# A change to a kernel

A Trainium2 kernel in raw Bass. Each change is traced through the code before it is run; then its result is given, and at the end why.

## The inputs

From the reference program:

~~~python
D_MODEL = 1024
BATCH = 1
SEQ = 1024
DEPTH = 1
D_MIX = D_MODEL
HEAD_DIM = 64
N_Q_HEADS = 8
N_KV_HEADS = 2
Q_PER_KV = N_Q_HEADS // N_KV_HEADS
D_ATTN = N_Q_HEADS * HEAD_DIM
D_CONV = D_MIX - D_ATTN
CONV_WIDTH = 31
WINDOW = 128
BLOCK = 128
N_BUCKETS = 32
MAX_EXACT = N_BUCKETS // 2
MAX_DISTANCE = 128
D_FF = int(math.ceil(8 * D_MODEL / 3 / 256) * 256)
EPS = 1e-6
D_Q = N_Q_HEADS * HEAD_DIM
D_KV = N_KV_HEADS * HEAD_DIM
D_IN = D_Q + 2 * D_KV + 2 * D_CONV
CHUNK = 64
Q_BLOCK = 128
MEM_LEN = 256
MLA_HEADS = 4
MLA_Q_RANK = 256
MLA_KV_RANK = 128
MLA_NOPE = 64
MLA_ROPE = 32
MLA_V = 128
ROPE_THETA = 10000.0
FOX_HEADS = 4
FOX_DIM = 64
CHK_HEADS = 4
CHK_DIM = 64
CHK_LEFT = 8
BAND = (CHK_LEFT + 1) * CHUNK
REL_MAX = 128
REL_SIZE = (CHUNK - 1) + REL_MAX + 1
A_WIDTH = MLA_HEADS * MLA_V
B_WIDTH = FOX_HEADS * FOX_DIM
C_WIDTH = CHK_HEADS * CHK_DIM
MIX_WIDTH = A_WIDTH + B_WIDTH + C_WIDTH
IN_WIDTH = sum(IN_SIZES)
CROSS_HEADS = 4
CROSS_DIM = 128
def setup_inputs(seed=0):
    out = dict(first_inputs(seed))
    for name, value in second_inputs(seed + 1).items():
        if name != "x":
            out[name + "_2"] = value
    return out
def setup_inputs(seed=0):
    import zlib
    import numpy as np
    out = dict(_drawn_inputs(seed))
    spreads = {}
    factors = {'attn_sinks': 8.0,
     'q_norm_2': 6.653,
     'norm_cross_2': 8.0,
     'norm_mem_2': 8.0,
     'norm_ffn_2': 2.757}
    for name, (base, spread) in spreads.items():
        noise = np.random.default_rng([zlib.crc32(name.encode()), seed]).standard_normal(out[name].shape)
        drawn = base * np.exp(spread * noise) if base else spread * noise
        out[name] = jnp.asarray(drawn.astype(out[name].dtype))
    for name, factor in factors.items():
        out[name] = (out[name] * factor).astype(out[name].dtype)
    return out
~~~

## The kernel

This version passes the check below. Parts that the changes do not touch are left out, as marked.

~~~python
import math
from contextlib import ExitStack
import numpy as np
import concourse.bass as bass
from concourse import mybir
F32 = mybir.dt.float32
F32R = mybir.dt.float32r
ACT = mybir.ActivationFunctionType
ALU = mybir.AluOpType
AX = mybir.AxisListType
S = 1024
D = 1024
# ... lines 13 to 17 left out
NEG = -1e30
TAPS = 31
KB = 1024
RT = D ** -0.5
RING = 5
SCRATCH = 1024
class Signal:
    def __init__(self, port, sem, step=1):
        self.port, self.sem, self.step, self.n, self.at = port, sem, step, 0, {}
    def up(self, key):
        self.n += self.step
        self.at[key] = self.n
        if self.port is not None:
            self.port.newest = (self, key)
        return self.sem, self.step
# ... lines 33 to 41 left out
    def wait_ge(self, signal, key):
        if self.counting:
            return
        value = signal.at[key]
        if self.met.get(signal.sem.name, 0) < value:
            self.met[signal.sem.name] = value
            self.e.wait_ge(signal.sem, value)
# ... lines 49 to 54 left out
def constants():
    ident = np.eye(128, dtype=np.float32)
    q = np.arange(128)
    causal = np.where(q[None, :] <= q[:, None], 0.0, -NEG).astype(np.float32)
# ... lines 59 to 66 left out
def layouts(given):
    x = given["x"]
    turned = x.T.reshape(8, 128, S).transpose(1, 0, 2)
# ... lines 70 to 72 left out
    taps = per_channel.reshape(TAPS + 3, 4, 128).transpose(2, 1, 0)
    p, j = np.arange(128)[:, None], np.arange(256)[None, :]
    dist = 128 + p - j
    row = np.where((dist >= 0) & (dist < 128), bucket_of(np.maximum(dist, 0)), 32)
    near = np.concatenate([given["rel_bias"], np.full((1, 8), NEG, np.float32)], 0)[row].transpose(0, 2, 1)
    j = np.arange(640)[None, :]
    row = np.clip(512 + p - j, -63, 128) + 63
    row = np.where(((p < 64) & (j >= 576)) | ((p >= 64) & (j < 64)), 192, row)
# ... lines 81 to 88 left out
def weight_chunks(I, t2):
    plan, first = [], {}
    def cols(w, c0, nk=8, n=128):
        src = w[:, c0:c0 + n].rearrange("(k p) c -> p k c", p=128)
# ... lines 93 to 121 left out
        first[name] = len(plan)
# ... lines 123 to 128 left out
    w_in, w_in2, w_ckv = I["w_in"], I["w_in_2"][0], I["w_ckv_2"][0]
# ... lines 130 to 166 left out
        src = I["w_uq_2"][0][k * 128:(k + 1) * 128, :].rearrange("p (h c) -> p h c", h=4)
        for a, b, at in ((0, 96, 0), (80, 96, 96), (64, 80, 112)):
# ... lines 169 to 196 left out
def build(nc, ctx, I, out_dram):
# ... lines 198 to 205 left out
    def sb(name, shape, at, dt=F32):
# ... lines 207 to 209 left out
    P = ctx.enter_context(nc.psum_tensor("P", [128, 8, 512], F32))
    PF = P[:, :, :].rearrange("p b n -> p (b n)")
    stage = [sb(f"stage{i}", [128, 1024], off["stage"] + 4 * KB * i) for i in range(2)]
    WH = [sb(f"wh{i}", [128, 1024], off["wh"] + 4 * KB * i, F32R) for i in range(RING)]
    WL = [sb(f"wl{i}", [128, 1024], off["wl"] + 4 * KB * i, F32R) for i in range(RING)]
    WS = [sb(f"ws{i}", [128, 1024], off["wl"] + 4 * KB * i) for i in range(RING)]
    stage += [sb("stage2", [128, 1024], off["sg"]), big("stage3", [128, 1024], 72)]
    AH = sb("ah", [128, 8, 1024], off["ah"], F32R)
    AL = sb("al", [128, 8, 1024], off["al"], F32R)
    SG = [sb(f"sg{i}", [128, 512], off["sg"] + 2 * KB * i) for i in range(2)]
    at = off["small"]
# ... lines 221 to 225 left out
    ident, nhalf, epsc, sinks, nsink = (smalls[n] for n in ("ident", "nhalf", "epsc", "sinks", "nsink"))
    stats, causal, fbias, gx = (smalls[n] for n in ("stats", "causal", "fbias", "gx"))
    ra = smalls["ra"][:, :].rearrange("p (a b) -> p a b", a=2)
    PE, AC, DV, PL = Port(), Port(), Port(), Port()
    SP = Port()
    engines = (PE, AC, DV, PL)
    def signal(port, name, step=1):
        return Signal(port, ctx.enter_context(nc.semaphore(name)), step)
    def landing(name):
        return signal(None, name, 16)
    mm, tp, sc, pv = (signal(PE, "pe_" + n) for n in ("products", "transposes", "scores", "values"))
    wh, ah, cp, ex, sq, gl = (signal(AC, "act_" + n) for n in (
        "weight_hi", "rows_hi", "copies", "exps", "squares", "gates"))
    al, ev, xn, res, mx, sm, tap, zf, wd = (signal(DV, "dve_" + n) for n in (
        "rows_lo", "evacuated", "normed", "residual", "maxima", "small", "taps", "fills", "weight_lo"))
    wl, rs, ro, pz = (signal(PL, "pool_" + n) for n in ("weight_lo", "inverse_roots", "rope", "fills"))
    ws = signal(PL, "pool_weight_sums")
    su = signal(DV, "dve_weight_sums")
    tk = signal(DV, "dve_token_scaled")
    nb = signal(AC, "act_negated_biases")
    ep = signal(AC, "act_tap_products")
    pt = signal(PL, "pool_taps")
    nr = signal(PL, "pool_normalised")
    l_last = landing("l_last")
    l_const, l_misc, l_b1, l_b2, l_mem, l_kv, l_gout, l_nar, l_fb, l_rq, l_xkv = (landing("l_" + n) for n in (
        "const", "misc", "b1", "b2", "mem", "kv", "gout", "nar", "fb", "rq", "xkv"))
    l_gb, l_xr, l_h, l_ff = ([landing(f"l_{n}{i}") for i in range(2)] for n in ("gb", "xr", "h", "ff"))
    l_stage = [landing(f"l_stage{i}") for i in range(4)]
    l_raw = [landing(f"l_raw{i}") for i in range(12)]
    l_xd = [landing(f"l_xd{i}") for i in range(2)]
# ... lines 256 to 267 stand in the diff
                port.wait_ge(*other.stage_end[stage_name])
    h1, h2, h3, h4 = (nc.dram_tensor(n, (S, D), F32, kind="Internal").ap() for n in ("h1", "h2", "h3", "h4"))
    ff_dram = nc.dram_tensor("ff_rows", (HF, 128, 7 * 512), F32, kind="Internal").ap()
# ... lines 271 to 273 left out
    def col(at, n=1):
        return stats[:, at:at + n]
    def norm_cols(p, t):
        return [col(64 * (p % 2) + 8 * t + i) for i in range(8)]
    plan, first = weight_chunks(I, t2_dram)
    lows_by_dve = {*range(22), *range(first["chunk"], first["chunk"] + 4)}
    chunk_done = {}
# ... lines 281 to 322 left out
    def ring_free(port, user):
        for before in ring_before[user]:
            if before is not None and before[0] == "down":
                port.wait_ge(*down_done(*before[1:]))
            elif before is not None:
                name, i = before
                port.wait_ge(*(chunk_done.get(i, (mm, None)) if name is None else (mm, (name, UNITS[i]))))
# ... lines 330 to 335 left out
    def lows(n):
        return (wd if n in lows_by_dve else wl), n
# ... lines 338 to 346 left out
    def slot_free(port, n):
        before = slot_before[n]
        if before is not None:
# ... lines 350 to 354 left out
            else:
                port.wait_ge(*lows(before))
    def load_to(c):
        e = SP.e
        while loaded[0] < min(c + 1, len(plan)):
# ... lines 360 to 363 left out
            if down_name and 28 <= i < 39:
                SP.wait_ge(l_t2[(i - 28) % 2], (down_name, i - 28))
            for dst, src in plan[n][1]:
                e.dma_start(dst(stage[place(n)]), src).then_inc(*l_stage[place(n)].up(n))
            loaded[0] += 1
    def send_to(c):
        e = AC.e
        while sent[0] < min(c + 1, len(plan)):
            n = sent[0]
            if in_sevens(n)[0] is None and in_downs(n)[0] is None:
                AC.wait_ge(l_stage[place(n)], n)
                ring_free(AC, (None, n))
                e.activation(WH[n % RING][:, 0:plan[n][0]], stage[place(n)][:, 0:plan[n][0]], ACT.Copy).then_inc(*wh.up(n))
# ... lines 377 to 388 left out
    def low_by_dve_to(c):
        while lowered_by_dve[0] <= c:
            if lowered_by_dve[0] in lows_by_dve:
                low_half(DV, lowered_by_dve[0], wd)
            lowered_by_dve[0] += 1
# ... lines 394 to 397 left out
    def claim(b, sig, key):
        if b in held:
            PE.wait_ge(*held[b])
        held[b] = (sig, key)
    def mm3(out, lh, ll, rh, rl, start, stop, onto=False):
        e = PE.e
        e.matmul(out, lh, rh, start=start, stop=False, skip_group_check=onto)
        e.matmul(out, lh, rl, start=False, stop=False, skip_group_check=onto)
        return e.matmul(out, ll, rh, start=False, stop=stop, skip_group_check=onto)
# ... lines 407 to 416 left out
    def transposed_hi(n, key, banks, t, k0, free=()):
# ... lines 418 to 437 left out
    def columns_group(key, i, th, c, b, freed, rows, nk=8, last=1):
        claim(b, *freed)
        PE.wait_ge(*lows(c))
        wait_rows(PE, rows)
        W, w = WH[c % RING], WL[c % RING]
        for k in range(nk):
            ins = mm3(P[:, b, :], W[:, 128 * k:128 * k + 128], w[:, 128 * k:128 * k + 128],
                      AH[:, k, 512 * th:512 * th + 512], AL[:, k, 512 * th:512 * th + 512], k == 0, k == nk - 1)
        ins.then_inc(*mm.up((key, i, th)))
        if th == last:
            chunk_done[c] = (mm, (key, i, last))
# ... lines 449 to 453 left out
        W, w = WH[c % RING], WL[c % RING]
# ... lines 455 to 481 left out
    class Pass:
# ... lines 483 to 567 left out
        def freed(self, t):
# ... lines 569 to 610 left out
        kk, at = {"B11": (k, 0), "B21": (4 + k, 0), "B22": (4 + k, 512), "T1": (k, 512)}[op]
        return AH[:, kk, at:at + 512], AL[:, kk, at:at + 512]
    class PairedPass(Pass):
# ... lines 614 to 617 left out
        def part(self, op, u):
# ... lines 619 to 628 left out
        def whole(self, op, u):
# ... lines 630 to 682 left out
        def third_dve(self, u):
            t3 = self.whole("T3", u)
            DV.wait_ge(ev, (self.name, "T2", u))
            DV.e.tensor_tensor(t3, self.whole("T2", u), t3, ALU.subtract).then_inc(*ev.up((self.name, "T3", u)))
        def fourth_dve(self, u):
            t4 = self.whole("T4", u)
            DV.wait_ge(ev, (self.name, "T2", u))
            DV.e.tensor_tensor(t4, t4, self.whole("T2", u), ALU.subtract).then_inc(*ev.up((self.name, "T4", u)))
        def upper_act(self, op, u):
# ... lines 692 to 696 left out
            AC.e.activation(self.part(op, u)[0], self.whole(op, u), ACT.Copy).then_inc(*ah.up((self.name, op, u)))
        def lower_dve(self, op, u):
            hi, lo = self.part(op, u)
            DV.wait_ge(ah, (self.name, op, u))
            DV.e.tensor_tensor(lo, self.whole(op, u), hi.bitcast(F32), ALU.subtract).then_inc(
# ... lines 702 to 708 left out
    def rows_pe(ps, base, orders, slot, ready, last_turn=None):
        name, c = ps.name, base
        for j in range(2):
# ... lines 712 to 726 left out
            for p in range(0, body):
                PE.wait_ge(*lows(c + p // 2))
# ... lines 729 to 742 left out
            for t in range(NT):
                for p in range(body, len(ks)):
                    PE.wait_ge(*lows(c + p // 2))
# ... lines 746 to 778 left out
    x0 = [big(f"x0_{i}", [128, 1024], kb) for i, kb in enumerate((68.5, 72.5, 76.5, 80.5, 32))]
    xt = big("xt", [128, 8, 1024], 0)
    q1 = big("q1", [128, 4, 1024], 0)
# ... lines 782 to 791 left out
    hp_split = hp[:, :, :].rearrange("p c (two n) -> p c two n", two=2)
    acc_split = acc[:, :, :].rearrange("p c (two n) -> p c two n", two=2)
    SPLIT = (1, 3)
# ... lines 795 to 834 stand in the diff
        load_to(first["kvq"] + 4)
# ... lines 836 to 855 stand in the diff
        DV.wait_ge(l_gx, "gx")
        DV.wait_ge(ah, ("x", k, th))
        DV.e.scalar_tensor_tensor(AL[:, k, cs], xt[:, k, cs], gx[:, k:k + 1], AH[:, k, cs].bitcast(F32), ALU.mult,
                                  ALU.subtract).then_inc(*al.up(("x", k, th)))
    def first_piece_hi(part):
        AC.wait_ge(*((l_stage[0], 0) if part else (l_w0, "w0")))
        AC.e.activation(WH[0][:, 512 * part:512 * part + 512], stage[0][:, 512 * part:512 * part + 512],
                        ACT.Copy).then_inc(*wh.up(0 if part else "w0"))
    def first_piece_lo(part):
        ws = slice(512 * part, 512 * part + 512)
# ... lines 866 to 872 stand in the diff
        PE.wait_ge(rs, ("x", th))
        for t in range(4):
            ins = PE.e.transpose(P[:, ROOT_BANKS[th], 128 * t:128 * t + 128],
                                 col(80 + 4 * th + t).to_broadcast([128, 128]), ident[:, :])
        ins.then_inc(*tp.up(("x_roots", th)))
    def token_roots_dve(th):
# ... lines 879 to 914 stand in the diff
        PE.ends("u0")
        for c in range(2, 4):
            for th in range(2):
                for i in range(2):
                    u_unit(c, i, th)
        c = first["kvq"]
        for i, name in enumerate(KVQ):
            for th in range(2):
                columns_group(name, 0, th, c + i, KVQ_BANKS[name][th], (cp, (name, th)), [("x", 7, th)])
            if name == "q0":
                for g in range(2):
                    claim(g, cp, ("v1", g))
                    for th in range(2):
                        PE.wait_ge(cp, ("v", th))
                    for j in range(4):
                        t = 4 * g + j
                        ins = e.transpose(P[:, g, 128 * j:128 * j + 128], v1t[:, 128 * t:128 * t + 128], ident[:, :])
                    ins.then_inc(*tp.up(("v1", g)))
        PE.ends("q3")
    taps, last_tap, products, pool_taps = [], {}, [], []
    def in_turn(first, second):
        mixed, first, second = [], list(first), list(second)
        while first or second:
# ... lines 938 to 944 stand in the diff
                (name, c, 0) for name in ("rows", "edge", "first", "both")] + [("sum", c, j) for j in range(16)] + [("out", c, 0)])
        else:
            taps.extend(("whole", c, w) for w in range(SHARED))
    def split_tap(name, c, j):
        e = DV.e
        x_even, x_odd, y_even, y_odd = hp_split[:, c, 0, :], hp_split[:, c, 1, :], acc_split[:, c, 0, :], acc_split[:, c, 1, :]
        even, odd = (P[:, b, :] for b in TAP_BANKS)
# ... lines 952 to 956 left out
        if (name, j) in (("even", 0), ("odd", 1), ("whole", 0)):
# ... lines 958 to 960 left out
            DV.wait_ge(zf, "hp")
            if c > 1:
                DV.wait_ge(tap, ("out", 1, 0) if c == 2 else ("whole", 2, SHARED - 1))
# ... lines 964 to 994 left out
        elif name == "sum":
            part = (odd, even)[j % 2]
# ... lines 997 to 1001 left out
            if j == 1:
                ins = e.tensor_scalar(part, x_even[:, 1:513], w, None, ALU.mult)
            else:
                ins = e.scalar_tensor_tensor(y_odd if j == 14 else part, x_even[:, j:j + 512], w, part, ALU.mult,
                                             ALU.add if j else ALU.subtract)
        else:
            behind("sum")
            ins = e.tensor_tensor(y_odd, even, y_odd, ALU.add)
        ins.then_inc(*tap.up((name, c, j)))
# ... lines 1011 to 1018 stand in the diff
    ADDED = [(c, a, b, w) for c, a, b, w in PRODUCTS if (c, a, w) not in STARTS]
    ADDED_AT = {(c, a, w): k for k, (c, a, b, w) in enumerate(ADDED)}
    def some_products(n):
        e = AC.e
        while products and n > 0:
            c, a, b, w = products.pop(0)
            src, weight = hp[:, c, w + a:w + b], cwt[:, c, w:w + 1]
            if (c, a, w) in STARTS:
                for th in range(a // 512, b // 512):
                    AC.wait_ge(ev, ("u", c, th))
                AC.wait_ge(l_misc, "all")
                AC.wait_ge(zf, "hp")
                e.activation(acc[:, c, a:b], src, ACT.Identity, bias=cwt[:, c, 31:32], scale=weight).then_inc(
                    *ep.up((c, a, w)))
            else:
                k = ADDED_AT[c, a, w]
                for th in range(b // 512):
                    AC.wait_ge(ev, ("u", c, th))
                if k >= 2:
                    c2, a2, _, w2 = ADDED[k - 2]
                    AC.wait_ge(pt, (c2, a2, w2))
                e.activation(tap_products[k % 2][:, 0:b - a], src, ACT.Copy, scale=weight).then_inc(*ep.up((c, a, w)))
            n -= (b - a) / 512
    def pool_taps(c):
        for k, (c_, a, b, w) in enumerate(ADDED):
            if c_ == c:
                PL.wait_ge(ep, (c, a, w))
                if c:
                    PL.wait_ge(tap, ("whole", 2, SHARED - 1))
                if k:
                    c2, a2, _, w2 = ADDED[k - 1]
                    PL.wait_ge(pt, (c2, a2, w2))
                PL.e.tensor_tensor(acc[:, c, a:b], acc[:, c, a:b], tap_products[k % 2][:, 0:b - a], ALU.add).then_inc(
                    *pt.up((c, a, w)))
    def mixer1_act():
# ... lines 1054 to 1062 stand in the diff
        first_piece_hi(1)
        for k in range(4, 8):
# ... lines 1065 to 1088 stand in the diff
                send_to(2 * c + 2 + th)
                some_products(8)
        c = first["kvq"]
# ... lines 1092 to 1098 stand in the diff
                for g in range(2):
                    for s_ in range(2):
                        ins = e.activation(kp1[64 * s_:64 * s_ + 64, 2 * g + s_, cs], P[64 * g:64 * g + 64, b, :], ACT.Copy)
            elif name == "v":
                ins = e.activation(v1t[:, cs], P[:, b, :], ACT.Copy)
            else:
                ins = e.activation(q1[:, int(name[1]), cs], P[:, b, :], ACT.Copy, scale=-0.125)
            ins.then_inc(*cp.up((name, th)))
        send_to(c)
        for i, name in enumerate(KVQ):
            for th in range(2):
# ... lines 1110 to 1112 left out
                some_products(4)
            if name == "q0":
# ... lines 1115 to 1119 left out
                e.activation(b1[:, :, :], b1[:, :, :], ACT.Copy, scale=-1.0).then_inc(*nb.up("b1"))
        some_products(len(PRODUCTS))
        AC.ends("q3")
    def mixer1_dve():
# ... lines 1124 to 1129 stand in the diff
        for c in (0, 2):
            e.memset(hp[:, c, 0:30], 0.0)
# ... lines 1132 to 1153 stand in the diff
                                SG[th][:, :].rearrange("p (n two) -> p two n", two=2), ALU.mult).then_inc(*ev.up(("u", c, th)))
            else:
                e.tensor_tensor(hp[:, c, 30 + 512 * th:542 + 512 * th], P[:, u_bank(c, 1, th), :], SG[th][:, :],
                                ALU.mult).then_inc(*ev.up(("u", c, th)))
        first_piece_lo(0)
        for k in range(4):
            x_turned_lo(k, 0)
        first_piece_lo(1)
        for k in range(4, 8):
# ... lines 1163 to 1233 stand in the diff
    ML = sb("ml", [128, 8, 256], off["al"] + 16 * KB, F32R)
    mem_sq = sb("mem_sq", [128, 1024], off["ah"] + 16 * KB)
    memx = [sb(f"memx{i}", [128, 1024], off["ah"] + (24 + 4 * i) * KB) for i in range(2)]
    gmem = sb("gmem", [128, 1024], off["al"] + 24 * KB)
# ... lines 1238 to 1264 left out
        at = 128 + 24 * (n % 3)
        return [col(at + 8 * i, 8) for i in range(3)]
    def conv_cols(tb):
        at = 280 + 10 * (tb % 4)
# ... lines 1269 to 1271 left out
    def mem_loads():
        e = SP.e
        after(SP, "q3")
        for i in range(2):
            e.dma_start(memx[i][:, :], I["mem_2"][0][128 * i:128 * i + 128, :]).then_inc(*l_mem.up(("x", i)))
        e.dma_start(gmem[:, :], I["norm_mem_2"][0].partition_broadcast(128)).then_inc(*l_mem.up("all"))
# ... lines 1278 to 1282 left out
    def swa_pe():
# ... lines 1284 to 1298 left out
        def turns(i):
            W, b = swa_width(i), 3 + i % 2
            nb = W // 128
            claim(b, *((ev if swa_on_dve(i) else cp), ("swa_pt", i)))
            PE.wait_ge(nr, ("swa", i))
# ... lines 1304 to 1308 left out
        def values(i):
            n, g = swa[i]
            nb, b = swa_width(i) // 128, 5 + n % 2
            if g == 0:
                claim(b, al, (("swa", n), 0))
            PE.wait_ge(*((ev if swa_on_dve(i) else cp), ("swa_pt", i)))
            for gg in range(2):
                PE.wait_ge(cp, ("v1", gg))
            for kb in range(nb):
                for j in range(2):
                    ins = e.matmul(P[64 * j:64 * j + 64, b, 128 * g:128 * g + 128],
                                   v1[:, n + 1 - nb + kb, 64 * (g // 2):64 * (g // 2) + 64],
                                   pt1[i % 2][:, nb * j + kb, :], start=kb == 0, stop=kb == nb - 1)
            ins.then_inc(*pv.up(("swa", i)))
# ... lines 1323 to 1327 left out
        def conv_turn(tb):
            b = SWA_BANK["yc", tb]
            claim(b, cp, ("yc", tb))
            for c in range(4):
                PE.wait_ge(*((tap, ("out", c, 0)) if c in SPLIT else (pt, (2, 0, TAPS - 1))))
# ... lines 1333 to 1385 left out
    def swa_pt_view(i):
        nb = swa_width(i) // 128
        return pt1[i % 2][:, 0:2 * nb, :], P[:, 3 + i % 2, 0:256 * nb].rearrange("p (k c) -> p k c", c=128)
    def swa_act():
        e = AC.e
        def turned(i):
            if not swa_on_dve(i):
                AC.wait_ge(tp, ("swa", i))
                if i >= 2:
                    AC.wait_ge(pv, ("swa", i - 2))
                out, in_ = swa_pt_view(i)
                e.activation(out, in_, ACT.Copy).then_inc(*cp.up(("swa_pt", i)))
        def exps(i):
# ... lines 1399 to 1403 left out
            for j in range(2):
                ins = e.activation(s[:, j, 0:W + 1], s[:, j, 0:W + 1], ACT.Exp, bias=nm[:, 2 * g + j:2 * g + j + 1],
                                   scale=-1.0, accum_out=rsum[:, 2 * g + j:2 * g + j + 1])
            ins.then_inc(*ex.up(("swa", i)))
        for i in range(N1 + 4):
# ... lines 1409 to 1418 left out
            for tb in conv_step(i - 3):
# ... lines 1420 to 1422 left out
                e.activation(yc1[tb][:, :], yc1[tb][:, :], ACT.Identity, bias=conv_cols(tb)[4],
                             scale=conv_cols(tb)[3]).then_inc(*cp.up(("yn", tb)))
# ... lines 1425 to 1427 left out
            if i in (5, 6):
                k = i - 5
                AC.wait_ge(l_mem, "all")
                if k:
                    AC.wait_ge(rs, ("mem", 0))
                e.activation(mem_sq[:, :], memx[k][:, :], ACT.Square, scale=RT, accum_out=mem_cols(k)[0]).then_inc(
                    *sq.up(("mem", k)))
            if 8 <= i <= 11:
                k, g = (i - 8) // 2, i % 2
                AC.wait_ge(tp, ("mem", k, g))
                AC.wait_ge(rs, ("mem", 1))
# ... lines 1439 to 1452 left out
    def swa_dve():
        e = DV.e
        def turned(i):
            if swa_on_dve(i):
                DV.wait_ge(tp, ("swa", i))
                DV.wait_ge(pv, ("swa", i - 2))
                out, in_ = swa_pt_view(i)
                e.tensor_copy(out, in_).then_inc(*ev.up(("swa_pt", i)))
        def inverse_sums(i):
            n, g = swa[i]
            rsum, _, rden = swa_rows(n)
            DV.wait_ge(ex, ("swa", i))
            if i >= 12:
                DV.wait_ge(nr, ("swa", i - 12))
            e.reciprocal(rden[:, 2 * g:2 * g + 2], rsum[:, 2 * g:2 * g + 2]).then_inc(*sm.up(("swa_rden", i)))
        def maxima(i):
# ... lines 1469 to 1472 left out
            DV.wait_ge(nb, "b1")
            DV.wait_ge(sm, "nsink")
            if i in (2, 3):
                DV.wait_ge(pt, (2, 0, TAPS - 1))
            if i >= 4:
                DV.wait_ge(tp, ("swa", i - 4))
            elif i < 2:
                DV.wait_ge(tp, ("v1", 1))
            for j in range(2):
                ins = e.tensor_tensor_reduce(out=s[:, j, 1:W + 1], in0=P[:, b, 256 * j:256 * j + W],
                                             in1=b1[:, 2 * g + j, 256 - W:256], scale=1.0,
                                             scalar=nsink[:, 2 * g + j:2 * g + j + 1], op0=ALU.add, op1=ALU.min,
                                             accum_out=nm[:, 2 * g + j:2 * g + j + 1])
            ins.then_inc(*mx.up(("swa", i)))
        def conv_stat(tb):
            bs, mv = conv_cols(tb)[0:2]
            DV.wait_ge(cp, ("yc", tb))
# ... lines 1490 to 1499 stand in the diff
                low_by_dve_to(LOW_AT[i])
            if 9 <= i <= 12:
                k, g = (i - 9) // 2, (i - 9) % 2
# ... lines 1503 to 1509 left out
            if 3 <= i <= N1 + 2:
                turned(i - 3)
# ... lines 1512 to 1518 left out
            if i in (7, 8):
                k = i - 7
                DV.wait_ge(rs, ("mem", k))
# ... lines 1522 to 1530 left out
    def swa_pool():
# ... lines 1532 to 1539 left out
        def normalised(i):
# ... lines 1541 to 1543 left out
            PL.e.tensor_tensor(p, p, swa_rows(n)[2][:, 2 * g:2 * g + 2].unsqueeze(2).to_broadcast([128, 2, W]),
                               ALU.mult).then_inc(*nr.up(("swa", i)))
        PL.wait_ge(pt, (2, 0, TAPS - 1))
        for i in range(2):
            sink_column(i)
        for i in range(N1 + 4):
# ... lines 1550 to 1558 left out
            for tb in conv_step(i - 1):
                bs, mv, v, r, d = conv_cols(tb)
                inverse_rms(mv[:, 1:2], epsc[:, 0:1], v, r, ("yc", tb), (sm, ("mv", tb)))
                PL.wait_ge(rs, ("yc", tb))
# ... lines 1563 to 1580 left out
    def z_act(th, c):
        cs = slice(512 * th, 512 * th + 512)
# ... lines 1583 to 1587 left out
        AC.e.activation(ZS[c][:, :], P[:, LN_BANKS[th][c], :], ACT.Silu, bias=cwt[:, c, 33:34],
                        scale=cwt[:, c, 32:33]).then_inc(*gl.up(("z", th, c)))
        if not z_on_dve(th, c):
            AC.wait_ge(gl, ("z", th, c))
# ... lines 1592 to 1594 left out
    def z_dve(th, c):
        cs = slice(512 * th, 512 * th + 512)
        if z_on_dve(th, c):
            DV.wait_ge(gl, ("z", th, c))
# ... lines 1599 to 1612 left out
        for th in range(2):
# ... lines 1614 to 1635 left out
        for th in range(2):
# ... lines 1637 to 1650 left out
        for th in range(2):
# ... lines 1652 to 1684 left out
    class DownPass(Pass):
# ... lines 1686 to 1724 left out
        def sums_pool(self, t):
            if self.g_post is not None:
                s, v, _, _, r = norm_cols(self.p, t)[0:5]
                inverse_rms(s, epsc[:, 0:1], v, r, (self.name, "r1", t), (sq, (self.name, "row", t)))
        def residual_dve(self, t):
            e = DV.e
            x, landed = self.old_rows(t)
            row = CR[t][:, :]
# ... lines 1733 to 1767 left out
        def squares_pool(self, t):
            _, v0, _, _, _, s2, v2, r2 = norm_cols(self.p, t)
# ... lines 1770 to 1798 left out
    class LoadedPass(PairedPass):
# ... lines 1800 to 1820 left out
        def keep_act(self, t):
            self.began(AC)
            AC.wait_ge(ev, (self.name, "m0", t))
            AC.e.activation(self.xn_of(t)[:, 0:512], M0[t][:, :], ACT.Square, scale=RT,
                            accum_out=norm_cols(self.p, t)[0]).then_inc(*sq.up((self.name, "m0", t)))
# ... lines 1826 to 1939 left out
    CR = [big(f"cr{i}", [128, 1024], 16 + 4 * i) for i in range(NT)]
# ... lines 1941 to 1950 left out
    class Ffn:
# ... lines 1952 to 2044 left out
        def pe(self):
            T = self.turned
# ... lines 2047 to 2139 left out
        def act(self):
            T = self.turned
# ... lines 2142 to 2329 left out
        def dve(self):
            T = self.turned
# ... lines 2332 to 2558 left out
        def pool(self):
            T = self.turned
# ... lines 2561 to 2598 left out
        at = 326 + 8 * (i % 4)
        return col(at, 4), col(at + 4, 4)
    def head_cols(x):
        at = 358 + 2 * (x % 4)
# ... lines 2603 to 2752 left out
                    port.e.tensor_copy(dst, src).then_inc(*ev.up((self.kind, "pt", x, g)))
# ... lines 2754 to 2879 left out
    def token_group(key, base, per, width, bank, freed, rows, between=None, tiles=range(NT)):
# ... lines 2881 to 2915 left out
        for th in (1, 0):
# ... lines 2917 to 2992 left out
        for th in (1, 0):
# ... lines 2994 to 3007 left out
        turned = [big(f"pt2_{i}", [128, 5, 128], 57.5 + 2.5 * i) for i in range(2)] + [
            sb("pt2_2", [128, 5, 128], off["extra"])]
# ... lines 3010 to 3080 left out
        at = 378 + 6 * (t % 4)
# ... lines 3082 to 3103 left out
        cs = slice(512 * th, 512 * th + 512)
# ... lines 3105 to 3111 left out
        cs = slice(512 * th, 512 * th + 512)
# ... lines 3113 to 3143 left out
        for th in range(2):
# ... lines 3145 to 3159 left out
        def values(t, piece):
            b, c = fv_bank(t), first["fv"] + piece
            if piece == 0:
                claim(b, cp, ("fv", t))
            PE.wait_ge(*lows(c))
            for ii in range(4):
                p, cs = 4 * piece + ii, slice(256 * ii, 256 * ii + 256)
                ins = mm3(P[:, b, 0:256], AH[:, p, 128 * t:128 * t + 128], AL[:, p, 128 * t:128 * t + 128],
                          WH[c % RING][:, cs], WL[c % RING][:, cs], p == 0, p == 7)
            if piece:
                ins.then_inc(*mm.up(("fv", t)))
# ... lines 3171 to 3193 left out
        def turned(t):
            b, cs = narrow_turn_bank(t), slice(128 * t, 128 * t + 128)
            AC.wait_ge(tp, ("nar", t))
            e.activation(CH[:, :, cs], P[:, b, 0:384].rearrange("p (k c) -> p k c", k=3), ACT.Copy).then_inc(
                *ah.up(("nar", t)))
            e.activation(kpe[64:96, cs], P[64:96, b, 384:512], ACT.Copy)
            e.activation(fl[0:4, cs], P[0:4, b, 384:512], ACT.Copy).then_inc(*cp.up(("nar", t)))
# ... lines 3201 to 3238 left out
        def turned(t):
            b, cs = narrow_turn_bank(t), slice(128 * t, 128 * t + 128)
            DV.wait_ge(ah, ("nar", t))
            DV.wait_ge(cp, ("nar", t))
            e.tensor_tensor(CL[:, :, cs], P[:, b, 0:384].rearrange("p (k c) -> p k c", k=3), CH[:, :, cs].bitcast(F32),
                            ALU.subtract).then_inc(*al.up(("nar", t)))
# ... lines 3245 to 3296 left out
        probs = [sb(f"p3_{i}", [128, 1024], off["ah"] + 4 * KB * i) for i in range(3)]
        turned = [[sb(f"pt3_0{i}", [128, 4, 128], off["ah"] + 12 * KB + 2 * KB * i) for i in range(2)],
                  [sb("pt3_10", [128, 4, 128], off["extra"] + 12 * KB), sb("pt3_11", [128, 4, 128], off["wl"] + 12 * KB)],
                  [sb(f"pt3_2{g}", [128, 4, 128], off["wh"] + (16 - 2 * g) * KB) for g in range(2)]]
# ... lines 3301 to 3431 left out
        b, cs = mla_bank("mq", h, th), slice(512 * th, 512 * th + 512)
# ... lines 3433 to 3439 left out
        chunk_done[c] = (mm, ("mq", h, th))
    def mla_keys_pe(h, th):
        c = first["uq"] + 1
        b, cs, ws = mla_bank("mk", h, th), slice(512 * th, 512 * th + 512), slice(192 * h, 192 * h + 128)
# ... lines 3444 to 3449 left out
        b, cs = mla_bank("mv", t, t // 4), slice(128 * t, 128 * t + 128)
# ... lines 3451 to 3454 left out
        chunk_done[c] = (mm, ("mv", t))
# ... lines 3456 to 3463 left out
        src = P[:, mla_bank(name, x, th), :]
        key, cs = ((name, x) if name == "mv" else (name, x, th)), slice(512 * th, 512 * th + 512)
# ... lines 3466 to 3480 left out
        b, cs = mla_bank("mq", h, th), slice(512 * th, 512 * th + 512)
# ... lines 3482 to 3489 left out
        cs = slice(512 * th, 512 * th + 512)
# ... lines 3491 to 3508 left out
        turned = [[big(f"pt4_{i}{g}", [128, 4, 128], (24, 32)[g] + 2 * i) for g in range(2)] for i in range(2)]
# ... lines 3510 to 3595 left out
        for m, th in XQ_ORDER:
# ... lines 3597 to 3634 left out
        pt, maximum, turns_by_dve, before_last_turn = Heads.pt, Heads.maximum, Heads.turns_by_dve, Heads.before_last_turn
        filling_act, mask_on_pe = Heads.filling_act, Heads.mask_on_pe
        probs = [big(f"p5_{i}", [128, 256], i) for i in range(3)]
        turned = [big(f"pt5_{i}", [128, 2, 128], 3 + i) for i in range(2)]
# ... lines 3639 to 3777 left out
    for port, program in programs:
# ... lines 3779 to 3828 left out
~~~

## The check

Each version is built for the chip and then run in the instruction-level simulator with its race detector on. The run must end, and the outputs must be finite and agree with the reference within bounds. A version can fail by a data race, a semaphore race, a deadlock, NaN or inf, wrong values, a read of memory that it has not written, or a refusal by the build. The simulator fills memory that was never written with NaN and refuses most reads of bytes that still belong to an earlier tile. The race detector takes semaphore waits and drains, with what follows from them, as order. Queue order serves between TensorE's matmuls and transposes, except in the row-tile case below; on another engine it does not order a compute instruction's write after an earlier compute instruction's read, whatever the distance. It also counts as data races, when nothing orders them, two engines on one PSUM bank and 32-partition quadrant, reads included; two matmuls from different row tiles of one tiling mode into one bank and quadrant; and two Pool instructions in which different Q7 cores both read or both write the same 16 partitions, the cores being counted from each operand's start partition. A wait on an engine's compute instruction covers its earlier compute instructions. Most reads of SBUF or PSUM bytes last written under another tensor's name are refused, padding included.

## Change 1, to the kernel above

~~~diff
--- before.py
+++ after.py
@@ -256,12 +256,13 @@
     l_t2 = [landing(f"l_t2{i}") for i in range(2)]
     l_x0 = [landing(f"l_x0{i}") for i in range(5)]
     l_xt = [landing(f"l_xt{i}") for i in range(8)]
+    l_xt2 = [landing(f"l_xt2_{i}") for i in range(2)]
     l_w0 = landing("l_w0")
     l_gx = landing("l_gx")
     l_out = [landing(f"l_out{i}") for i in range(4)]
     signals = [mm, tp, sc, pv, wh, ah, cp, ex, sq, gl, al, ev, xn, res, mx, sm, tap, zf, wd, wl, rs, ro, pz, ws, l_const,
                l_misc, l_b1, l_b2, l_mem, l_kv, l_gout, l_nar, l_fb, l_rq, l_xkv, *l_stage, *l_gb, *l_xr, *l_h,
-               *l_x0, *l_xt, l_w0, l_gx, l_last, *l_out, *l_ff, *l_raw, *l_t2, *l_xd, su, tk, nb, ep, pt, nr]
+               *l_x0, *l_xt, *l_xt2, l_w0, l_gx, l_last, *l_out, *l_ff, *l_raw, *l_t2, *l_xd, su, tk, nb, ep, pt, nr]
     def after(port, stage_name):
         for other in engines:
             if stage_name in other.stage_end:
@@ -795,40 +796,44 @@
     tap_sums = sb("tap_sums", [128, 4, 16], off["extra"])
     tap_products = [sb(f"tap_product{i}", [128, 1024], off["extra"] + 256 + 4 * KB * i) for i in range(2)]
     roots = sb("token_roots", [128, 1024], off["extra"] + 256 + 8 * KB)
-    def first_loads(port):
-        def first_piece(part, landing, key):
-            src = I["w_in"][512 * part:512 * part + 512, 1280:1408].rearrange("(k p) c -> p k c", p=128)
-            port.e.dma_start(stage[0][:, 512 * part:512 * part + 512].rearrange("p (k c) -> p k c", k=4), src).then_inc(
-                *landing.up(key))
-        first_piece(0, l_w0, "w0")
-        port.e.dma_start(gx[:, :], I["x_gains"]).then_inc(*l_gx.up("gx"))
-        port.e.dma_start(ident[:, :], I["c_ident"]).then_inc(*l_const.up("ident"))
-        first_piece(1, l_stage[0], 0)
+    def first_piece(port, part, landing, key):
+        src = I["w_in"][512 * part:512 * part + 512, 1280:1408].rearrange("(k p) c -> p k c", p=128)
+        port.e.dma_start(stage[0][:, 512 * part:512 * part + 512].rearrange("p (k c) -> p k c", k=4), src).then_inc(
+            *landing.up(key))
+    def turned_load(port, k, n, th):
+        cs = slice(512 * th, 512 * th + 512)
+        port.e.dma_start(xt[:, k:k + n, cs], I["x_turned"][:, k:k + n, cs]).then_inc(
+            *(l_xt2[k // 4] if th else l_xt[k]).up((k, th)))
+    def first_loads():
+        first_piece(AC, 0, l_w0, "w0")
+        AC.e.dma_start(gx[:, :], I["x_gains"]).then_inc(*l_gx.up("gx"))
+        first_piece(AC, 1, l_stage[0], 0)
     def input_loads():
         e = SP.e
-        def turned(k, n, th):
-            cs = slice(512 * th, 512 * th + 512)
-            e.dma_start(xt[:, k:k + n, cs], I["x_turned"][:, k:k + n, cs]).then_inc(*l_xt[k].up((k, th)))
-        def row(t):
-            if t >= 5:
-                SP.wait_ge(sq, ("x", t - 5))
-            e.dma_start(x0[t % 5][:, :], I["x"][128 * t:128 * t + 128, :]).then_inc(*l_x0[t % 5].up(t))
-        turned(0, 1, 0)
-        turned(1, 1, 0)
+        def row(x):
+            t = ROW_ORDER[x]
+            if x >= 5:
+                SP.wait_ge(sq, ("x", ROW_ORDER[x - 5]))
+            e.dma_start(x0[x % 5][:, :], I["x"][128 * t:128 * t + 128, :]).then_inc(*l_x0[x % 5].up(t))
+        turned_load(SP, 0, 1, 0)
+        turned_load(SP, 1, 1, 0)
         for k in range(2, 8, 2):
-            turned(k, 2, 0)
+            turned_load(SP, k, 2, 0)
+        e.dma_start(ident[:, :], I["c_ident"]).then_inc(*l_const.up("ident"))
         loaded[0] = 1
         load_to(1)
-        SP.wait_ge(ah, ("x", 3, 0))
-        turned(0, 4, 1)
+        row(0)
+        row(1)
         load_to(2)
-        SP.wait_ge(ah, ("x", 7, 0))
-        turned(4, 4, 1)
+        row(2)
+        row(3)
+        turned_load(SP, 0, 4, 1)
         load_to(3)
+        turned_load(SP, 4, 4, 1)
         e.dma_start(cwt[:, :, :], I["conv_taps"]).then_inc(*l_misc.up("taps"))
         e.dma_start(sinks[:, :], I["attn_sinks"].partition_broadcast(128)).then_inc(*l_misc.up("all"))
-        for t in range(8):
-            row(t)
+        for x in range(4, 8):
+            row(x)
     def mixer1_loads():
         e = SP.e
         input_loads()
@@ -836,20 +841,27 @@
         after(SP, "u0")
         e.dma_start(b1[:, :, :], I["near_bias"]).then_inc(*l_b1.up("all"))
         load_to(first["mem_k"] + 2)
-    def x_square(t):
-        AC.wait_ge(l_x0[t % 5], t)
-        AC.e.activation(x0[t % 5][:, :], x0[t % 5][:, :], ACT.Square, scale=RT, accum_out=col(64 + t)).then_inc(
+    ROW_ORDER = (4, 5, 6, 7, 0, 1, 2, 3)
+    def x_square(x):
+        t = ROW_ORDER[x]
+        AC.wait_ge(l_x0[x % 5], t)
+        AC.e.activation(x0[x % 5][:, :], x0[x % 5][:, :], ACT.Square, scale=RT, accum_out=col(64 + t)).then_inc(
             *sq.up(("x", t)))
     def x_root(th):
         DV.wait_ge(sq, ("x", 4 * th + 3))
         DV.e.tensor_scalar(col(72 + 4 * th, 4), col(64 + 4 * th, 4), EPS, None, ALU.add).then_inc(*sm.up(("x", th)))
-    def x_landed(port, k, th):
-        k -= k % 4 if th else k % 2 if k > 1 else 0
-        port.wait_ge(l_xt[k], (k, th))
+    def x_rooted(k):
+        DV.wait_ge(l_xt2[k // 4], (k - k % 4, 1))
+        DV.wait_ge(ev, ("x_roots", 1))
+        DV.e.tensor_tensor(xt[:, k, 512:1024], xt[:, k, 512:1024], roots[:, 512:1024], ALU.mult).then_inc(*tk.up(("x", k)))
     def x_turned_hi(k, th):
         cs = slice(512 * th, 512 * th + 512)
         AC.wait_ge(l_gx, "gx")
-        x_landed(AC, k, th)
+        if th:
+            AC.wait_ge(tk, ("x", k))
+        else:
+            x = k - k % 2 if k > 1 else k
+            AC.wait_ge(l_xt[x], (x, 0))
         AC.e.activation(AH[:, k, cs], xt[:, k, cs], ACT.Copy, scale=gx[:, k:k + 1]).then_inc(*ah.up(("x", k, th)))
     def x_turned_lo(k, th):
         cs = slice(512 * th, 512 * th + 512)
@@ -866,7 +878,7 @@
         DV.wait_ge(wh, 0 if part else "w0")
         DV.e.tensor_tensor(WL[0][:, ws], stage[0][:, ws], WH[0][:, ws].bitcast(F32), ALU.subtract).then_inc(
             *wd.up(0 if part else "w0"))
-    ROOT_BANKS = (2, 3)
+    ROOT_BANKS = (6, 7)
     def token_roots_pe(th):
         claim(ROOT_BANKS[th], ev, ("x_roots", th))
         PE.wait_ge(l_const, "ident")
@@ -879,36 +891,44 @@
         DV.wait_ge(tp, ("x_roots", th))
         DV.e.tensor_copy(roots[:, 512 * th:512 * th + 512], P[:, ROOT_BANKS[th], :]).then_inc(*ev.up(("x_roots", th)))
     def u_bank(c, i, th):
-        return (((0, 1), (0, 1)), ((6, 7), (4, 5)), ((6, 7), (4, 5)), ((0, 1), (6, 7)))[c][th][i]
+        return (((0, 1), (0, 1)), ((2, 3), (4, 5)), ((2, 3), (4, 5)), ((0, 1), (2, 3)))[c][th][i]
     GATE_AFTER = {(1, 0): 0, (2, 0): 1, (3, 0): 2, (0, 1): 1, (2, 1): 0, (3, 1): 2}
     KVQ = ("k", "v", "q0", "q1", "q2", "q3")
-    KVQ_BANKS = {"k": (4, 5), "v": (0, 1), "q0": (6, 7), "q1": (4, 5), "q2": (0, 1), "q3": (6, 7)}
-    TAP_BANKS = (2, 3)
+    KVQ_BANKS = {"k": (4, 5), "v": (0, 1), "q0": (2, 3), "q1": (4, 5), "q2": (0, 1), "q3": (2, 3)}
+    TAP_BANKS = (6, 7)
+    def u_freed(c, i, th):
+        if i:
+            return ev, ("u", c, th)
+        return (gl, ("u", c, 1)) if th else (ev, ("gate", c, 0))
     def u_unit(c, i, th):
-        freed = (ev, ("gate" if i == 0 else "u", c, th))
-        columns_group(("u", c), i, th, first["u"] + 2 * c + i, u_bank(c, i, th), freed, [("x", 7, th)])
-    def first_unit():
-        b, W, w = u_bank(0, 0, 0), WH[0], WL[0]
-        claim(b, ev, ("gate", 0, 0))
+        columns_group(("u", c), i, th, first["u"] + 2 * c + i, u_bank(c, i, th), u_freed(c, i, th), [("x", 7, th)])
+    def fed_unit(c, i, th):
+        n, b = first["u"] + 2 * c + i, u_bank(c, i, th)
+        W, w, cs = WH[n % RING], WL[n % RING], slice(512 * th, 512 * th + 512)
+        claim(b, *u_freed(c, i, th))
         for k in range(8):
-            if k % 4 == 0:
+            if n == 0 and k % 4 == 0:
                 PE.wait_ge(wd, 0 if k else "w0")
-            PE.wait_ge(al, ("x", k, 0))
-            ins = mm3(P[:, b, :], W[:, 128 * k:128 * k + 128], w[:, 128 * k:128 * k + 128], AH[:, k, 0:512],
-                      AL[:, k, 0:512], k == 0, k == 7)
-        ins.then_inc(*mm.up((("u", 0), 0, 0)))
+            elif n and k == 0:
+                PE.wait_ge(*lows(n))
+            PE.wait_ge(al, ("x", k, th))
+            ins = mm3(P[:, b, :], W[:, 128 * k:128 * k + 128], w[:, 128 * k:128 * k + 128], AH[:, k, cs], AL[:, k, cs],
+                      k == 0, k == 7)
+        ins.then_inc(*mm.up((("u", c), i, th)))
+        if th:
+            chunk_done[n] = (mm, (("u", c), i, th))
     def mixer1_pe():
         e = PE.e
-        PE.wait_ge(l_const, "ident")
-        for _ in range(24):
-            e.transpose(P[:, 7, 0:128], ident[:, :], ident[:, :])
-        first_unit()
+        PE.wait_ge(zf, "warm")
+        for _ in range(12):
+            e.matmul(P[:, 7, 0:128], causal[:, :], causal[:, :], start=True, stop=True)
+        fed_unit(0, 0, 0)
         u_unit(0, 1, 0)
+        token_roots_pe(1)
         u_unit(1, 0, 0)
         u_unit(1, 1, 0)
+        fed_unit(1, 0, 1)
         token_roots_pe(0)
-        u_unit(1, 0, 1)
-        token_roots_pe(1)
         u_unit(1, 1, 1)
         for i in range(2):
             u_unit(0, i, 1)
@@ -938,7 +958,7 @@
             mixed += first[0:1] + second[0:1]
             del first[0:1], second[0:1]
         return mixed
-    SHARED = 16
+    SHARED = 19
     def add_taps(c):
         if c in SPLIT:
             taps.extend(in_turn([("even", c, j) for j in range(16)], [("odd", c, j) for j in range(1, 16)]) + [
@@ -1011,8 +1031,9 @@
         last_tap[name, c] = (name, c, j)
     def some_taps(n):
         while taps and n > 0:
-            split_tap(*taps.pop(0))
-            n -= 1
+            op = taps.pop(0)
+            split_tap(*op)
+            n -= 1.8 if op[0] == "whole" else 1
     PRODUCTS = [(0, a, a + 512, w) for a in (0, 512) for w in range(TAPS)]
     PRODUCTS += [(2, 0, 1024, w) for w in range(SHARED, TAPS)]
     STARTS = {(0, 0, 0), (0, 512, 0)}
@@ -1054,9 +1075,16 @@
         e = AC.e
         del products[:]
         def gate(c, th):
-            AC.wait_ge(ev, ("gate", c, th))
-            e.activation(SG[th][:, :], SG[th][:, :], ACT.Sigmoid).then_inc(*gl.up(("u", c, th)))
-        first_loads(AC)
+            if th:
+                AC.wait_ge(mm, (("u", c), 0, 1))
+                if (c, 1) in GATE_AFTER:
+                    AC.wait_ge(ev, ("u", GATE_AFTER[c, 1], 1))
+                src = P[:, u_bank(c, 0, 1), :]
+            else:
+                AC.wait_ge(ev, ("gate", c, 0))
+                src = SG[0][:, :]
+            e.activation(SG[th][:, :], src, ACT.Sigmoid).then_inc(*gl.up(("u", c, th)))
+        first_loads()
         first_piece_hi(0)
         for k in range(4):
             x_turned_hi(k, 0)
@@ -1065,24 +1093,29 @@
             x_turned_hi(k, 0)
         sent[0] = 1
         send_to(1)
-        for k in range(4):
-            x_turned_hi(k, 1)
+        x_square(0)
+        x_square(1)
         send_to(2)
-        for k in range(4, 8):
+        x_square(2)
+        x_square(3)
+        for k in range(3):
             x_turned_hi(k, 1)
         send_to(3)
-        for t in range(8):
-            x_square(t)
+        for k in range(3, 8):
+            x_turned_hi(k, 1)
+        for x in range(4, 8):
+            x_square(x)
         gate(0, 0)
         gate(1, 0)
         products.extend(PRODUCTS)
-        some_products(6)
+        some_products(4)
         gate(1, 1)
         send_to(4)
-        some_products(8)
+        some_products(4)
         gate(0, 1)
         send_to(5)
         AC.ends("u0")
+        some_products(7)
         for c in range(2, 4):
             for th in range(2):
                 gate(c, th)
@@ -1092,7 +1125,7 @@
         exp_table()
         def kv_copy(name, th):
             b = KVQ_BANKS[name][th]
-            AC.wait_ge(tk, (name, th))
+            AC.wait_ge(*((mm, (name, 0, 1)) if th else (tk, (name, 0))))
             after(AC, "u0")
             cs = slice(512 * th, 512 * th + 512)
             if name == "k":
@@ -1124,6 +1157,7 @@
         e = DV.e
         del taps[:]
         last_tap.clear()
+        e.memset(causal[:, :], 0.0).then_inc(*zf.up("warm"))
         e.memset(epsc[:, 0:1], EPS)
         e.memset(epsc[:, 1:2], 0.0).then_inc(*zf.up("eps"))
         e.memset(nhalf[:, :], -0.5).then_inc(*zf.up("nhalf"))
@@ -1132,22 +1166,21 @@
         for c in SPLIT:
             ins = e.memset(hp_split[:, c, :, 0:15], 0.0)
         ins.then_inc(*zf.up("hp"))
-        def gate(c, th):
-            DV.wait_ge(mm, (("u", c), 0, th))
-            DV.wait_ge(ev, ("x_roots", th))
-            if (c, th) in GATE_AFTER:
-                DV.wait_ge(ev, ("u", GATE_AFTER[c, th], th))
-            e.tensor_tensor(SG[th][:, :], P[:, u_bank(c, 0, th), :], roots[:, 512 * th:512 * th + 512],
-                            ALU.mult).then_inc(*ev.up(("gate", c, th)))
-        def rooted(b, th, key, *ready):
+        def gate(c):
+            DV.wait_ge(mm, (("u", c), 0, 0))
+            DV.wait_ge(ev, ("x_roots", 0))
+            if (c, 0) in GATE_AFTER:
+                DV.wait_ge(ev, ("u", GATE_AFTER[c, 0], 0))
+            e.tensor_tensor(SG[0][:, :], P[:, u_bank(c, 0, 0), :], roots[:, 0:512], ALU.mult).then_inc(*ev.up(("gate", c, 0)))
+        def rooted(b, key, *ready):
             DV.wait_ge(*ready)
-            DV.wait_ge(ev, ("x_roots", th))
-            e.tensor_tensor(P[:, b, :], P[:, b, :], roots[:, 512 * th:512 * th + 512], ALU.mult).then_inc(*tk.up(key))
-        def values(c, th):
-            rooted(u_bank(c, 1, th), th, ("u", c, th), mm, (("u", c), 1, th))
+            DV.wait_ge(ev, ("x_roots", 0))
+            e.tensor_tensor(P[:, b, :], P[:, b, :], roots[:, 0:512], ALU.mult).then_inc(*tk.up(key))
+        def values(c):
+            rooted(u_bank(c, 1, 0), ("u", c, 0), mm, (("u", c), 1, 0))
         def glu(c, th):
             DV.wait_ge(gl, ("u", c, th))
-            DV.wait_ge(tk, ("u", c, th))
+            DV.wait_ge(*((mm, (("u", c), 1, 1)) if th else (tk, ("u", c, 0))))
             if c in SPLIT:
                 e.tensor_tensor(hp_split[:, c, :, 15 + 256 * th:271 + 256 * th],
                                 P[:, u_bank(c, 1, th), :].rearrange("p (n two) -> p two n", two=2),
@@ -1163,71 +1196,70 @@
             x_turned_lo(k, 0)
         lowered_by_dve[0] = 1
         low_by_dve_to(1)
+        low_by_dve_to(2)
+        x_root(1)
+        token_roots_dve(1)
         for k in range(4):
-            x_turned_lo(k, 1)
-        low_by_dve_to(2)
+            x_rooted(k)
+            if k:
+                x_turned_lo(k - 1, 1)
+        low_by_dve_to(3)
         for k in range(4, 8):
-            x_turned_lo(k, 1)
-        low_by_dve_to(3)
+            x_rooted(k)
+            x_turned_lo(k - 1, 1)
+        x_turned_lo(7, 1)
+        x_root(0)
         DV.wait_ge(l_misc, "all")
         e.tensor_copy(tap_sums[:, :, 0:1], cwt[:, :, 0:1])
         pairs_of_taps = cwt[:, :, 1:31].rearrange("p c (j two) -> p c two j", two=2)
         e.tensor_tensor(tap_sums[:, :, 1:16], pairs_of_taps[:, :, 0, :], pairs_of_taps[:, :, 1, :], ALU.add).then_inc(
             *tap.up("tap_sums"))
         e.tensor_scalar(nsink[:, :], sinks[:, :], -1.0, None, ALU.mult).then_inc(*sm.up("nsink"))
-        x_root(0)
-        x_root(1)
         token_roots_dve(0)
-        gate(0, 0)
-        values(0, 0)
+        gate(0)
+        values(0)
         glu(0, 0)
-        gate(1, 0)
-        values(1, 0)
+        gate(1)
+        values(1)
         glu(1, 0)
-        token_roots_dve(1)
-        gate(1, 1)
+        glu(1, 1)
         low_by_dve_to(4)
-        values(1, 1)
-        glu(1, 1)
         add_taps(1)
-        some_taps(4)
-        gate(0, 1)
-        some_taps(6)
-        values(0, 1)
+        some_taps(14)
         glu(0, 1)
         low_by_dve_to(5)
         DV.ends("u0")
-        some_taps(4)
         for c in range(2, 4):
-            for th in range(2):
-                gate(c, th)
-                low_by_dve_to(2 * c + 2 + th)
-                some_taps(5)
-                values(c, th)
-                glu(c, th)
-                some_taps(5)
+            some_taps(9)
+            gate(c)
+            low_by_dve_to(2 * c + 2)
+            some_taps(5)
+            values(c)
+            glu(c, 0)
+            some_taps(12)
+            glu(c, 1)
+            low_by_dve_to(2 * c + 3)
             add_taps(c)
         low_by_dve_to(first["kvq"])
         for i, name in enumerate(KVQ):
-            for th in range(2):
-                rooted(KVQ_BANKS[name][th], th, (name, th), mm, (name, 0, th))
-                some_taps(6)
-                if th == 0:
-                    low_by_dve_to(first["kvq"] + i + 3)
+            rooted(KVQ_BANKS[name][0], (name, 0), mm, (name, 0, 0))
+            some_taps(7)
+            low_by_dve_to(first["kvq"] + min(i, 4) + 3)
+            some_taps(7)
         DV.ends("q3")
     def mixer1_pool():
-        for th in range(2):
+        for th in (1, 0):
             inverse_root(col(72 + 4 * th, 4), col(80 + 4 * th, 4), ("x", th), (sm, ("x", th)))
         PL.ends("u0")
-        pool_taps(0)
-        after(PL, "u0")
-        PL.wait_ge(pt, (0, 512, TAPS - 1))
+        PL.wait_ge(al, ("x", 7, 1))
+        PL.wait_ge(rs, ("x", 0))
         for g in range(2):
             for s_ in range(2):
                 z = 64 * (1 - s_)
                 ins = PL.e.memset(kp1[z:z + 64, 2 * g + s_, :], 0.0)
         ins.then_inc(*pz.up("kp1"))
         PL.wait_ge(pz, "kp1")
+        pool_taps(0)
         pool_taps(2)
         PL.ends("q3")
     MH = sb("mh", [128, 8, 256], off["ah"] + 16 * KB, F32R)
@@ -1490,10 +1522,11 @@
             e.bn_stats(bs, yc1[tb][:, :]).then_inc(*sm.up(("bn", tb)))
             DV.wait_ge(sm, ("bn", tb))
             e.bn_aggr(mv, bs).then_inc(*sm.up(("mv", tb)))
-        some_taps(len(taps))
         for i in range(N1 + 4):
             if i < N1:
                 maxima(i)
+            if i < 8:
+                some_taps(2 if i < 7 else 2 * len(taps))
             if 1 <= i <= N1:
                 inverse_sums(i - 1)
             if i in LOW_AT and i > 15:
~~~

### Trace

1. Diff in order.
 - New semaphores `l_xt2` (two).
 - `first_loads` and `input_loads` are rearranged: `ident` moves to SP, rows come in `ROW_ORDER`, and the waits before the second half of `xt` go.
 - `x_rooted` multiplies `xt[:, k, 512:1024]` in place by `roots`; `tk` orders it.
 - `ROOT_BANKS` and `TAP_BANKS` become 6 and 7; u and KVQ use 0 to 5.
 - `u_freed` and `fed_unit` are new, and the warm-up reads `causal`.
 - `SHARED` becomes 19, and whole taps cost 1.8.
 - Gates, copies and glu of th=1 read PSUM unscaled.
 - Pool clears `kp1` earlier.
 - Leftover taps may run inside `swa_dve`.

2. Landing semaphores. Does a wait name a key that was raised? `turned_load(SP, 0, 4, 1)` raises `l_xt2[0]` at (0,1), and the second raises `l_xt2[1]` at (4,1). `x_rooted(k)` waits for `(k - k % 4, 1)`, so k=0, 3, 7 give (0,1), (0,1), (4,1). For th=0, k=0, 1, 2, 7 wait on 0, 1, 2, 6, all raised. Each semaphore takes one DMA, so no second increment can meet the wait.

3. Row order. `x0[x % 5]` is reloaded at x=5 after `sq` of row 4, at x=6 after row 5 and at x=7 after row 6. These are the earlier users of slots 0, 1 and 2. `x_root(1)` waits for row 7, which is index 3; `x_root(0)` waits for row 3, index 7. On ACT all the needed squares come at or before the waited one, and a wait covers earlier instructions.

4. The in-place product. DVE copies bank 7 to `roots` and waits `ev ("x_roots", 1)` before reading them. ACT reads `xt` after `tk ("x", k)`. `x_turned_lo(k, 1)` waits `ah`, which follows `tk`, so DVE's own read-after-write is ordered through ACT. The root is now applied once for th=1: sigmoid, glu and `kv_copy` take PSUM directly, while th=0 keeps `rooted`. No half is scaled twice or left unscaled.

5. Start-up cycle.
 - SP: `load_to(1)`, rows 0 and 1, `load_to(2)`, rows 2 and 3, `xt` 0–3, `load_to(3)`, `xt` 4–7.
 - ACT: `send_to(1)`, squares 0 and 1, `send_to(2)`, squares 2 and 3, high halves 0–2, `send_to(3)`, high halves 3–7.
 - DVE: lows 1 and 2, `x_root(1)`, roots, then `x_rooted(0..3)` with lows of k-1.
 - PE: units (0,0,0) and (0,1,0), then `token_roots_pe(1)`, before unit (1,1,0), which needs lows(3).

 At DVE k=3 the low half of k=2 needs ACT's high half 2, issued before `send_to(3)`. `low_by_dve_to(3)` needs `wh` 3, and ACT has no earlier wait on k=3. `x_root(0)` comes after low 7, and ACT reaches the last squares after high 7. No cycle appears.

6. u banks. Units with c=1 use (2,3) and (4,5), c=0 uses (0,1) twice, c=2 (2,3) and (4,5), c=3 (0,1) and (2,3). The claim of bank 0 at (0,0,1) waits for `ev gate 0 0`; bank 4 at c=2 waits for `gl ("u",1,1)`, the sigmoid that reads it; bank 5 waits for `ev ("u",1,1)`. KVQ then claims 4 after `gl ("u",2,1)` and 2 after `gl ("u",3,1)`. Each is the true last reader. SG[1] is reused after `ev` of units 1, 0 and 2, as `GATE_AFTER` says.

7. Banks 6 and 7. The warm-up writes bank 7 and the root transposes follow on PE, which the Trainium skill gives as in-order for matmuls. DVE reads after `tp`. Taps write 6 and 7 later: `x_rooted` has waited on the bank 7 copy, and `gate(0)` on the bank 6 copy.

8. The warm-up operand. `causal` is cleared by DVE and raised as `zf "warm"`; PE waits for it, so no unwritten bytes are read. The operands are fp32 in SBUF, 128 by 128. The later load of `causal` stands in left-out lines. `ident` is still waited for before the root transposes.

9. Do taps reach the attention loop, where `values` uses bank 6? Channel 1 has 16+15+4+16+1 = 52 taps. Runs of 14, 9, 5, 12 and 9 take 49. The next 5 take three and two whole taps; 12 takes seven more wholes. Ten wholes remain when channel 3 is added. KVQ: i=0 takes 4+4; i=1 takes two wholes and four taps, then 7, so 11. i=2 gives 25, i=3 39, i=4 all 52. The list is empty before `swa_dve`, so the calls there do nothing. PE's bank 6 use at n=1 follows exponentials that follow `maxima`, which comes after the DVE taps. That orders it.

10. Products against whole taps. Pool waits for `("whole", 2, 18)`, issued at DVE i=1. ACT's counts are 15 before the loop and 47 after it, then 4 per copy; the first channel 2 product comes at (v,1). The one that needs Pool's first channel 2 sum comes at q0. DVE at i=1 needs only the v product. No cycle. `STARTS` and `ADDED` derive from `SHARED`, so 19 to 30 are covered exactly once.

11. `kp1`. The Pool clear waits for `al ("x",7,1)`, which ends all `xt` reads on ACT and DVE, and for `rs ("x",0)`, which follows all squares. Where `kp1` lies is left out, but these waits cover both early groups, `xt` and `x0`. Its two partition halves are disjoint from the copies' halves. The taps that follow wait for `pz`.

12. `low_by_dve_to(first["kvq"] + min(i, 4) + 3)` stops one chunk earlier. `low_by_dve_to` catches up with any skipped chunk at its next call, and `LOW_AT` steps exist. Whether every step comes before its PE user lies in left-out lines.

13. Forecast. The printed code shows no fault. The riskiest new access is the in-place scaling of `xt`, closed by `AC.wait_ge(tk, ("x", k))` and `DV.wait_ge(ah, ("x", k, th))`. Residual risk lies in the delayed chunk and in aliases not printed. A pass is expected.

Verdict before the run: it passes the check (chance of passing: 71 in 100).

### Result

The version passed the check. It also gave the right result on a Trainium2 chip.

## Why change 1 passed

A near version failed with a data race:

~~~text
RaceCondition: Serialization hazard (Pool instruction with Q7 core 4 writing SBUF partitions 64-79 then Pool instruction with Q7 core 0 writing SBUF partitions 64-79): the earlier instruction is Pool instruction #7 and engine Pool is only synchronized with Pool instructions through #6 when the current instruction issues; two Q7 cores both reading, or both writing, the same 16 SBUF partitions at the same time can corrupt data and hang the Pool engine (seen on trn2 hardware). Make the Pool engine wait for the earlier instruction's completion before it issues the current one.
Earlier instruction:
[cut]
~~~

From that version to this one:

~~~diff
--- before.py
+++ after.py
@@ -1253,4 +1253,5 @@
         PL.ends("u0")
         PL.wait_ge(al, ("x", 7, 1))
+        PL.wait_ge(rs, ("x", 0))
         for g in range(2):
             for s_ in range(2):
~~~

The riskiest move is Pool's clear of `kp1`, now ahead of `pool_taps(0)`. Before the change, `PL.wait_ge(pt, (0, 512, TAPS - 1))` stood before it. Its first trip, g=0 and s_=0, has z=64. By the check's rule the Q7 cores are counted from the operand's start partition, so core 0 writes partitions 64-79. A write that starts at partition 0 gives those partitions to core 4. The Trainium skill's GPSIMD page says that consecutive Pool instructions are no barrier between cores.

The instructions in front are those of `inverse_root`, last for th=0. `PL.wait_ge(rs, ("x", 0))` makes Pool wait for the inverse root raised under that key, so the two core mappings do not overlap.

The near version lacked only that line. Its message reports core 4, then core 0, writing 64-79, with Pool synchronized only through #6 and the earlier write being #7. The pair is likely the last `inverse_root` write for th=0 and the first clear; the text is cut and that body is not printed. The wait on `al` does not cover Pool's write for th=0, since DVE issues `x_root(0)` only after `x_turned_lo(7, 1)`. After the clear, `PL.wait_ge(pz, "kp1")` guards the full-partition taps in the same way.

The trace in hindsight. The forecast was right. Step 11 quoted the deciding wait, `rs ("x",0)`, but credited it only with ordering the `xt` and `x0` groups. It never counted Q7 cores for operands starting at 64, although the check names that race. Step 13 put the greatest risk on the in-place scaling of `xt`; the near run shows this clear was one line from failure.

One statement in step 10 is false: `STARTS` is the fixed set `{(0, 0, 0), (0, 512, 0)}` and does not derive from `SHARED`; only `PRODUCTS`, and through it `ADDED`, does. Its conclusion stands, since `range(SHARED, TAPS)` gives Pool the taps 19 to 30 once each. The recounts hold: 52 taps per split channel, 49 of them taken before the run that reaches the whole taps, 10 wholes left, 15 then 47 products.

Steps 8, 11 and 12 rested partly on left-out lines: the load of `causal`, the place of `kp1`, and `LOW_AT`. The pass settles these for the check, and the chip run gave the right result.

To carry over. When a Pool instruction whose operand starts at partition 64 is moved behind other Pool work, count the Q7 cores from each operand's start and look for a Pool wait that covers the preceding Pool write, or an explicit drain, on both sides of the move.
